# A change to a kernel

A Trainium2 kernel in raw Bass. Each change is traced through the code before it is run; then its result is given, and at the end why.

## The inputs

From the reference program:

~~~python
D_MODEL = 1024
BATCH = 1
SEQ = 128
DEPTH = 1
DEC_BATCH = 1
DEC_SEQ = 256
PAST_LEN = 128
GRID_W = 64
D_MIX = D_MODEL
D_RNN = D_MIX // 2
D_FOURIER = D_MIX - D_RNN
RNN_HEADS = 8
RNN_HEAD_DIM = D_RNN // RNN_HEADS
CONV_W = 4
CONV_LEFT = 2
RG_C = 8.0
FOURIER_GROUPS = 4
FOURIER_GROUP_DIM = D_FOURIER // FOURIER_GROUPS
D_IN = 2 * D_RNN + D_FOURIER
N_GROUPS = 4
EXPERTS_PER_GROUP = 4
N_EXPERTS = N_GROUPS * EXPERTS_PER_GROUP
TOP_K = 2
D_EXPERT = D_MODEL // 2
ALPHA = (2.0 * DEPTH) ** 0.25
BETA = (8.0 * DEPTH) ** -0.25
LN_EPS = 1e-5
N_MOD = 6
kernel_name = "hybrid_rglru_fnet_hmoe_flow_step"
~~~

The reference program's inputs, by name, type and shape:

~~~text
x_prompt: float32 [1, 128, 1024]
x_sample: float32 [1, 256, 1024]
state_rglru: float32 [1, 1, 2, 512]
c: float32 [1, 1024]
c_ctx: float32 [1024]
ln_in_g: float32 [1024]
ln_in_b: float32 [1024]
w_ada: float32 [1, 1024, 6144]
b_ada: float32 [1, 6144]
w_in: float32 [1, 1024, 1536]
conv_w: float32 [1, 4, 512]
conv_b: float32 [1, 512]
rg_wa: float32 [1, 2, 8, 64, 64]
rg_ba: float32 [1, 2, 512]
rg_wi: float32 [1, 2, 8, 64, 64]
rg_bi: float32 [1, 2, 512]
rg_lam: float32 [1, 2, 512]
fn_w: float32 [1, 4, 128, 128]
fn_b: float32 [1, 512]
w_out: float32 [1, 1024, 1024]
ln1_g: float32 [1, 1024]
ln1_b: float32 [1, 1024]
router_g_w: float32 [1, 1024, 4]
router_g_b: float32 [1, 4]
router_e_w: float32 [1, 1024, 16]
router_e_b: float32 [1, 16]
ex_w_gate: float32 [1, 16, 1024, 512]
ex_w_up: float32 [1, 16, 1024, 512]
ex_w_down: float32 [1, 16, 512, 1024]
ln2_g: float32 [1, 1024]
ln2_b: float32 [1, 1024]
~~~

## The kernel

This version passes the check below. Parts that the changes do not touch are left out, as marked.

~~~python
from contextlib import ExitStack
import numpy as np
import concourse.bass as bass
from concourse import mybir
F32 = mybir.dt.float32
F32R = mybir.dt.float32r
BF16 = mybir.dt.bfloat16
I32 = mybir.dt.int32
ALU = mybir.AluOpType
ACT = mybir.ActivationFunctionType
AX = mybir.AxisListType
P = 128
D = 1024
KD = D // P
SEQ = 128
LAT = 256
TOK = SEQ + LAT
NT = TOK // P
DR = D // 2
CR = DR // P
FG = 4
NE = 16
NG = 4
EPG = NE // NG
FE = D // 2
KF = FE // P
# ... lines 27 to 29 left out
W = SEQ + 3 + LAT + 1
# ... lines 31 to 33 left out
XW = W + 3
UNIT = 4096
RING = 6
# ... lines 37 to 44 stand in the diff
NU = 3 * NE
LAST = NE - 1
G2_AT = NE - 3
C_ID = 0
C_COD16 = 128
# ... lines 50 to 56 stand in the diff
F_TRI = F_LAT + 2 * 512
NDFT = F_TRI + 2 * P
# ... lines 59 to 61 left out
def constants():
    c = np.zeros((P, NCONST), np.float32)
    c[:, C_ID:C_ID + P] = np.eye(P)
    c[:, C_IOTA:C_IOTA + NSLOT] = np.arange(NSLOT)
# ... lines 66 to 73 stand in the diff
    def dft(n):
        a = 2 * np.pi * (np.outer(np.arange(n), np.arange(n)) % n) / n
        return np.cos(a) / np.sqrt(n), np.sin(a) / np.sqrt(n)
# ... lines 77 to 92 left out
def build(nc, t):
    ctx = ExitStack()
    with ctx:
        def sem(name):
            return ctx.enter_context(nc.semaphore(name))
        def at(name, off, shape, dt=F32):
            return nc.alloc_sbuf_tensor_at(name, shape, dt, offset=off)
        base = (nc._sbuf_addr_for_side("left") + 31) // 32 * 32
        RB = UNIT * 4
# ... lines 102 to 105 left out
        place = [o]
        def keep(name, shape, dt=F32):
            n = int(np.prod(shape[1:])) * (2 if dt == BF16 else 4)
            n = (n + 31) // 32 * 32
            place[0] += n
            return at(name, place[0] - n, shape, dt)
        cst = keep("cst", [P, NCONST])
        tri_ones = keep("tri_ones", [P, 2, P], BF16)
# ... lines 114 to 119 stand in the diff
        cond32 = keep("cond32", [P, KD, 32])
# ... lines 121 to 126 stand in the diff
        pw = keep("pw", [P, 2, NT])
        wk = keep("wk", [P, 2, NT])
# ... lines 129 to 151 stand in the diff
        Prow = at("Prow", A0 + 9216, [P, 2, TOK])
        selA = at("selA", A0 + 26624, [P, 2, HS])
        xTa = at("xTa", A0 + 12288, [P, KD // 2, XCOL])
        xTb = at("xTb", rows0, [P, KD // 2, XCOL])
        assert 12288 + KD // 2 * XCOL * 4 <= 26624 and KD // 2 * XCOL * 4 <= 16384
        xs = [at("xs0", A0 + 26624, [P, KD, CAP]), at("xs1", A0 + 30720, [P, KD, CAP])]
        sg = at("sg", A0 + 34816, [P, FE])
        hid = at("hid", A0 + 36864, [P, FE])
        hTs = at("hTs", A0 + 38912, [P, KF, CAP])
        selT = [at("selT0", A0 + 40960, [P, TOK], F32R), at("selT1", A0 + 70016, [P, TOK], F32R)]
# ... lines 162 to 169 stand in the diff
        ln2 = at("ln2", rows0 + 6 * D * 4, [P, 2, D])
        hT = at("hT", B0, [P, KD, W])
# ... lines 172 to 179 stand in the diff
        dft = at("dft", o, [P, NDFT]); o += NDFT * 4
        fnw = at("fnw", o, [P, FG, P]); o += FG * P * 4
        hfb = at("hfb", o, [P, 2, W]); o += 2 * W * 4
# ... lines 183 to 196 left out
        PS = ctx.enter_context(nc.psum_tensor("PS", [P, 8, 512], F32))
        s = {n: sem(n) for n in (
            "const_in iota_in rowA_in rowB_in lnin_in wbd_in smallw_in ln1_in ln2_in rtr_in cols_ps "
            "cols_sb cond_done zeroed ln_xhat xT_ps xT_sb mrow_sb modT_ps mod_sb h_done win_ps win_sb "
            "conv_done gate_ps gate_act rec_v mult_done q_done ta_done sq_done scan_done gelu_t gelu_th "
            "gelu_done yr_done z_ps z_sb f_ps f_sb yf_ps yf_sb row_ps row_sb mix_ps x1n "
# ... lines 203 to 209 stand in the diff
            "out_done var_done root_done").split()}
        pos_in = [sem(f"pos_in{i}") for i in range(NT - 1)]
# ... lines 212 to 215 left out
        def need(eng, name, value):
            if isinstance(value, int) and value <= 0:
                return
            eng.wait_ge(s[name], value)
        def p1_loaded(eng, u):
            slot = (u + 1) % RING
            eng.wait_ge(ring_in[slot], 16 * ((u + 1) // RING + (slot > 0)))
# ... lines 223 to 252 left out
        def loaded(eng, v):
            eng.wait_ge(ring_in[v % SLOTS], 16 * (ring_base[v % SLOTS] + v // SLOTS + 1))
# ... lines 255 to 258 left out
        def tokens_of(eng, e):
            return eng.value_load(cnt[0:1, 1 + e:2 + e], min_val=0, max_val=TOK)
        def fork(eng, n, few, many):
            with eng.If(n > HALF):
                many()
            with eng.Else():
                few()
# ... lines 266 to 284 stand in the diff
                tokens = t["x_prompt"][0] if i == 0 else t["x_sample"][0, (i - 1) * P:i * P]
# ... lines 286 to 288 left out
            for u, (src, c0) in enumerate(p1_units):
                if u >= RING:
                    sp.wait_ge(s["p1_used"], used_before.get(u, u + 1 - RING))
                sp.dma_start(unit3(ring[(u + 1) % RING]), src[:, :, c0:c0 + 512]).then_inc(ring_in[(u + 1) % RING], 16)
# ... lines 293 to 300 left out
                if u == 12:
                    sp.dma_start(cst[:, C_IOTA:], t["const"][:, C_IOTA:]).then_inc(s["iota_in"], 16)
            for v, e, j in order:
# ... lines 304 to 307 left out
                else:
                    sp.wait_ge(s["unit_used"], v - SLOTS + 1)
                sp.dma_start(weights(v, D if j == 2 else 512), experts[j][:, e]).then_inc(ring_in[v % SLOTS], 16)
            sp.wait_ge(s["unit_used"], NU - SLOTS + 1)
# ... lines 312 to 314 left out
            most = most_of(sp)
            def again(k, pb, e):
                sp.wait_ge(s["ov_acc"], k * NT + 1)
                for j in range(3):
                    sp.dma_start(unit3(ring[j], D if j == 2 else 512),
                                 experts[j][:, bass.ds(e, 1)].rearrange("p a k n -> p (a k) n")).then_inc(s["ov_in"], 16)
            overflow(sp, most, again)
            for i in range(NT):
                sp.wait_ge(s["fin_done"], i + 1)
                dst = t["y_prompt"][0] if i == 0 else t["y_sample"][0, (i - 1) * P:i * P]
                sp.dma_start(dst, y12[:, i, :]).then_inc(s["out_done"], 16)
            sp.wait_ge(s["out_done"], 16 * NT)
        @block.scalar
        def _(act):
            n_step = [0]
# ... lines 330 to 333 left out
            def link(ins):
                n_step[0] += 1
                ins.then_inc(s["act_step"], 1)
                act.wait_ge(s["act_step"], n_step[0])
# ... lines 338 to 393 left out
            for w in range(12):
# ... lines 395 to 401 left out
                src = PS[:, w % 4, 0:W]
# ... lines 403 to 420 left out
            act.copy(tri_ones[:, :, :], dft[:, F_TRI:].rearrange("p (a n) -> p a n", n=P)).then_inc(s["tri_done"], 1)
            for n in range(4, 10):
                ada_rows(n)
            act.wait_ge(s["yr_done"], CR)
            for r in range(6):
                act.wait_ge(s["row_ps"], r + 1)
                act.copy(rows[:, r, :], PS[:, 6:8, :].rearrange("p a n -> p (a n)")).then_inc(s["row_sb"], 1)
# ... lines 428 to 436 left out
            def h2_high(i):
# ... lines 438 to 440 left out
                act.copy(h2H[:, i, :], tts[i]).then_inc(s["h2hi"], 1)
# ... lines 442 to 454 left out
            def x_out(n):
                h, k = n // KD, n % KD
                act.wait_ge(s["disp_ps"], n + 1)
                dst = (xTa if k < KD // 2 else xTb)[:, k % (KD // 2), h * HS:(h + 1) * HS]
                act.copy(dst, PS[:, 4 + n % 4, 0:HS]).then_inc(s["disp_sb"], 1)
# ... lines 460 to 466 left out
            act.copy(Prow[:, :, :], PS[:, 2:4, 0:TOK]).then_inc(s["prow_sb"], 1)
            for n in range(KD, 2 * KD):
# ... lines 469 to 475 stand in the diff
                    act.wait_ge(s["disp_sb"], 2 * KD)
                    act.wait_ge(s["sel_done"], 2 * NT)
# ... lines 478 to 497 stand in the diff
                    used(act, unit(e - 1, 2))
# ... lines 499 to 519 stand in the diff
                    used(act, unit(NE - 2, 0))
                act.wait_ge(s["g2_ps"], n + 1)
                act.copy(g2r[:, n // 2, (n % 2) * 512:(n % 2 + 1) * 512], PS[:, 7, :]).then_inc(s["g2_sb"], 1)
# ... lines 523 to 537 left out
            most = most_of(act)
            def again(k, pb, e):
                off = act.value_load(cnt[0:1, bass.ds(pb * NE + e + 1 + NE, 1)], min_val=0, max_val=NSLOT)
                act.wait_ge(s["ov_acc"], k * NT + 1)
                act.copy(xs[0][:, 0:KD // 2, :], xTa[:, :, bass.ds(off, CAP)])
                act.copy(xs[0][:, KD // 2:, :], xTb[:, :, bass.ds(off, CAP)]).then_inc(s["ov_xs"], 1)
                act.wait_ge(s["ov_g"], k + 1)
                act.activation(sg[:, :], PS[:, 0, :], ACT.Tanh, scale=0.5).then_inc(s["ov_sg"], 1)
                act.wait_ge(s["ov_ht"], k + 1)
                act.copy(hTs[:, :, :], PS[:, 2, :].rearrange("p (c n) -> p c n", n=P)).then_inc(s["ov_hts"], 1)
                act.wait_ge(s["ov_y"], k + 1)
                act.copy(yh[:, :], PS[:, 3:5, :].rearrange("p a n -> p (a n)")).then_inc(s["ov_yh"], 1)
# ... lines 550 to 553 left out
        def _(dve):
            n_step = [0]
            n_norm = [0]
            def step(ins):
                n_step[0] += 1
                ins.then_inc(s["dve_step"], 1)
            def link(ins):
                step(ins)
                dve.wait_ge(s["dve_step"], n_step[0])
# ... lines 563 to 615 left out
            def modulate(hf):
# ... lines 617 to 629 left out
                for k in range(k0, k0 + 4):
                    for q, (c0, n) in enumerate(SEG):
                        last = dve.tensor_scalar(hT[:, k, c0:c0 + n], hT[:, k, c0:c0 + n], cmod[:, 0, k, q:q + 1],
# ... lines 633 to 773 left out
            dve.tensor_tensor(rs[:, 4, :], rs[:, 2, :], rs[:, 1, :], ALU.subtract).then_inc(s["assign_done"], 1)
            link(dve.tensor_tensor_scan(rt[:, 3].rearrange("p i e -> p (i e)"), cst[:, C_SEG:C_SEG + NT * NE],
                                        rt[:, 4].rearrange("p i e -> p (i e)"), 0.0, ALU.mult, ALU.add))
            dve.tensor_tensor(before16[:, :, :], rt[:, 3], rt[:, 4], ALU.subtract).then_inc(s["assign_done"], 1)
# ... lines 778 to 783 left out
            dve.wait_ge(s["dve_step"], n_step[0] - 1)
            step(dve.tensor_reduce(pw[:, 0, :], rt[:, 3], AX.X, ALU.add))
            step(dve.tensor_reduce(pw[:, 1, :], rt[:, 4], AX.X, ALU.add))
            dve.wait_ge(s["dve_step"], n_step[0])
            dve.nop().then_inc(s["pw_done"], 1)
            def pick(m):
                h, i = m // NT, m % NT
                need(dve, "sel_done", m - 1)
                dve.tensor_scalar(selA[:, m % 2, :], cst[:, C_IOTA + h * HS:C_IOTA + (h + 1) * HS], pw[:, 0, i:i + 1],
                                  None, ALU.is_equal).then_inc(s["selA_done"], 1)
# ... lines 794 to 808 left out
            tot, off = totoff[:, 0, :], totoff[:, 1, :]
            link(dve.tensor_reduce(small[:, 0:1], tot, AX.X, ALU.max))
# ... lines 811 to 818 stand in the diff
                row = cst[:, C_ROW + q:C_ROW + q + 1]
                link(dve.tensor_scalar(io[:, q, :], off, row, 1.0, ALU.add, ALU.add))
# ... lines 821 to 826 stand in the diff
            link(dve.tensor_tensor(rs[:, 6, :], rs[:, 6, :], rs[:, 7, :], ALU.mult))
            link(dve.reciprocal(wk[:, 0, :], rs[:, 6, :]))
# ... lines 829 to 831 left out
            dve.tensor_tensor(comb[:, :, :], rt[:, 3], rt[:, 4], ALU.add).then_inc(s["comb_done"], 1)
            counts = {}
            def silu(e):
                counts[e] = tokens_of(dve, e)
                dve.wait_ge(s["sg_done"], e + 1)
                fork(dve, counts[e],
# ... lines 838 to 845 stand in the diff
                need(dve, "ht_ps", e)
                fork(dve, counts[e],
# ... lines 848 to 929 stand in the diff
                dve.wait_ge(s["ov_sg"], k + 1)
                dve.scalar_tensor_tensor(out=sg[:, :], in0=sg[:, :], scalar=1.0, in1=PS[:, 0, :],
                                         op0=ALU.add, op1=ALU.mult).then_inc(s["ov_silu"], 1)
                dve.wait_ge(s["ov_silu"], k + 1)
                dve.wait_ge(s["ov_u"], k + 1)
# ... lines 935 to 944 stand in the diff
                for i in range(NT):
# ... lines 946 to 951 left out
                    dve.tensor_tensor(y12[:, i, :], y12[:, i, :], gsum[:, :], ALU.add).then_inc(s["ov_acc"], 1)
# ... lines 953 to 969 left out
        def _(pool):
            n_step = [0]
            def link(ins):
                n_step[0] += 1
                ins.then_inc(s["pool_step"], 1)
                pool.wait_ge(s["pool_step"], n_step[0])
# ... lines 976 to 980 left out
            pool.memset(hT[:, :, W - 1:W], 0.0).then_inc(s["zeroed"], 1)
# ... lines 982 to 986 left out
            pool.wait_ge(s["conv_done"], CR)
# ... lines 988 to 1008 left out
            pool.dma_start(t["new_state"], strow[0:2 * CR, :]).then_inc(s["st_out"], 16)
            pool.wait_ge(s["st_out"], 16)
            pool.wait_ge(s["lg_ps"], 1)
# ... lines 1012 to 1017 stand in the diff
            pe.wait_ge(s["const_in"], 16)
# ... lines 1019 to 1021 left out
            pe.transpose(PS[:, 0, NA:NA + NB], rowB[0:NB, :], cst[0:NB, C_ID:C_ID + NB]).then_inc(s["cols_ps"], 1)
# ... lines 1023 to 1036 left out
            def ada_cols(n):
                c0 = ADA[n][0] * KD + 4 * ADA[n][1]
                if n in ADA_GROUPS:
                    pe.wait_ge(s["mod_sb"], n)
# ... lines 1041 to 1151 left out
            def row(r, j, q):
# ... lines 1153 to 1206 left out
            pe.transpose(PS[0:8, 2, 128:256], stin[:, 0:8], ident).then_inc(s["st_ps"], 1)
# ... lines 1208 to 1219 left out
            def dispatch(n):
                h, k = n // KD, n % KD
                if n >= 4:
                    pe.wait_ge(s["disp_sb"], n - 3)
# ... lines 1224 to 1233 left out
            pe.wait_ge(s["mod_sb"], 12)
# ... lines 1235 to 1238 left out
            for q in range(2):
                for i in range(NT):
                    mm = pe.matmul(PS[:, 2 + q, i * P:(i + 1) * P], pw[:, q, i:i + 1].broadcast_to([P, P]), ident,
                                   start=True, stop=True)
# ... lines 1243 to 1248 stand in the diff
                if j == 0:
                    counts[e] = tokens_of(pe, e)
                    need(pe, "silu_done", e)
                    pe.wait_ge(s["xs_ready"], e + 1)
# ... lines 1253 to 1256 left out
                def few():
                    for k in range(KD):
# ... lines 1259 to 1280 stand in the diff
                need(pe, "yh_done", e)
                need(pe, "yl_done", e)
                loaded(pe, v)
                w = weights(v, D)
                def few():
                    for f in range(KF):
                        x = hTs[:, f % 2, HALF * (f // 2):HALF * (f // 2 + 1)]
# ... lines 1288 to 1333 stand in the diff
                                   start=True, stop=True)
                mm.then_inc(s["g2_ps"], 1)
            pe.wait_ge(s["route_done"], 1)
# ... lines 1337 to 1368 stand in the diff
                for j in range(2):
# ... lines 1370 to 1384 left out
                pe.wait_ge(s["ov_sel"], k + 1)
# ... lines 1386 to 1420 left out
~~~

## The check

Each version is built for the chip and then run in the instruction-level simulator with its race detector on. The run must end, and the outputs must be finite and agree with the reference within bounds. A version can fail by a data race, a semaphore race, a deadlock, NaN or inf, wrong values, a read of memory that it has not written, or a refusal by the build. The simulator fills memory that was never written with NaN and refuses most reads of bytes that still belong to an earlier tile. The race detector takes semaphore waits and drains, with what follows from them, as order. Queue order serves between TensorE's matmuls and transposes, except in the row-tile case below; on another engine it does not order a compute instruction's write after an earlier compute instruction's read, whatever the distance. It also counts as data races, when nothing orders them, two engines on one PSUM bank and 32-partition quadrant, reads included; two matmuls from different row tiles of one tiling mode into one bank and quadrant; and two Pool instructions in which different Q7 cores both read or both write the same 16 partitions, the cores being counted from each operand's start partition. A wait on an engine's compute instruction covers its earlier compute instructions. Most reads of SBUF or PSUM bytes last written under another tensor's name are refused, padding included.

## Change 1, to the kernel above

~~~diff
--- before.py
+++ after.py
@@ -37,8 +37,12 @@
 SLOTS = 7
 NP1 = 17
 HALF = P // 2
+EXTRA = 32
+FIRST = HALF + EXTRA
 CAP = P
-PASSES = TOK // CAP
+PASSES = 1 + -(-(TOK - FIRST) // CAP)
+PAIRS = NE // 2
+PAIR_AT = 1 + NE + PASSES * NE
 NSLOT = 2 * TOK
 HS = NSLOT // 2
 XCOL = NSLOT + CAP
@@ -50,7 +54,7 @@
 C_COD4 = C_COD16 + 16
 C_SUM = C_COD4 + 4
 C_ROW = C_SUM + 2
-C_SEG = C_ROW + 4
+C_SEG = C_ROW + 1 + PASSES
 C_IOTA = C_SEG + 3 * NE
 NCONST = C_IOTA + NSLOT
 F_CH, F_CTX, F_LAT = 0, 256, 512
@@ -66,8 +70,9 @@
     c[:, C_COD16:C_COD16 + NE] = NE - np.arange(NE)
     c[:, C_COD4:C_COD4 + NG] = NG - np.arange(NG)
     c[:, C_ROW] = np.arange(P) % HALF
-    for pb in range(PASSES):
-        c[:, C_ROW + 1 + pb] = np.arange(P) + pb * CAP
+    c[:, C_ROW + 1] = HALF + np.arange(P) % EXTRA
+    for pb in range(1, PASSES):
+        c[:, C_ROW + 1 + pb] = np.arange(P) + FIRST + (pb - 1) * CAP
     c[:, C_SEG:C_SEG + 3 * NE] = (np.arange(3 * NE) % NE != 0)
     for q in range(2):
         c[q::32, C_SUM + q] = 1
@@ -114,6 +119,7 @@
         marks16 = keep("marks16", [P, NT, NE], BF16)
         before16 = keep("before16", [P, NT, NE], BF16)
         modT = keep("modT", [P, 6 * KD, 2])
+        yx0 = place[0]
         mrow = keep("mrow", [P, 512])
         cols = keep("cols", [P, NA + NB])
         cond = keep("cond", [P, KD, 2])
@@ -121,6 +127,7 @@
         cmod = keep("cmod", [P, 2, KD, 2])
         bga = keep("bga", [P, 16])
         spl = keep("spl", [P, 6, 8])
+        yx_end = place[0]
         stat = keep("stat", [P, NT, 16])
         stin = keep("stin", [P, 16])
         small = keep("small", [P, 8])
@@ -129,23 +136,30 @@
         comb = keep("comb", [P, NT, NE])
         totoff = keep("totoff", [P, 2, NE])
         io = keep("io", [P, 1 + PASSES, NE])
-        cnt = keep("cnt", [P, 1 + NE + PASSES * NE], I32)
+        cnt = keep("cnt", [P, PAIR_AT + PAIRS], I32)
+        wp = keep("wp", [P, PAIRS])
+        wx = keep("wx", [P, 1])
+        wacc = keep("wacc", [P, 2])
+        io_pair = keep("io_pair", [P, 2, PAIRS])
+        selx0 = place[0]
         strow = keep("strow", [P, P])
         wr = keep("wr", [P, KD, NG + NE])
         rb = keep("rb", [P, NG + NE])
         lg = keep("lg", [P, NT, NG + NE])
-        router0 = place[0]
         rt = keep("rt", [P, 8, NT, NE])
         rs = keep("rs", [P, 12, NT])
-        seltmp = at("seltmp", router0, [P, TOK])
         A0 = place[0]
+        yx = at("yx", yx0, [P, D], F32R)
+        selx = at("selx", selx0, [P, TOK], F32R)
+        assert yx0 + 4096 <= yx_end and selx0 + 1536 <= A0
+        wrow = cst[:, C_IOTA:C_IOTA + NSLOT].rearrange("p (q n) -> p q n", q=2)
         tts3 = at("tts3", A0 + 6144, [P, NT, D])
         tts = [tts3[:, i, :] for i in range(NT)]
         h2T = at("h2T", A0 + 18432, [P, KD, TOK])
         h2H = at("h2H", A0 + 30720, [P, NT, D], F32R)
         h2L = at("h2L", A0 + 43008, [P, NT, D], F32R)
         B0 = A0 + 39296
-        rows0 = A0 + 55680
+        rows0 = A0 + 55296
         end = rows0 + 8 * D * 4
         assert end <= base + nc.sbuf_bytes_remaining
         sel = at("sel", A0, [P, NT, NSLOT], F32R)
@@ -162,8 +176,6 @@
         y12 = at("y12", A0 + 43008, [P, NT, D])
         yh = at("yh", A0, [P, D], F32R)
         yl = at("yl", A0 + 4096, [P, D], F32R)
-        yh2 = at("yh2", A0 + 30720, [P, D], F32R)
-        yl2 = at("yl2", A0 + 34816, [P, D], F32R)
         gsum = at("gsum", A0 + 26624, [P, D])
         ring.append(at("ring6", rows0 + 4 * D * 4, [P, UNIT]))
         g2r = at("g2r", rows0 + 4 * D * 4, [P, 2, D])
@@ -172,8 +184,9 @@
         mixT = at("mixT", B0 + 6272, [P, CR, TOK])
         FTs = at("FTs", B0 + KD * W * 4, [P, 2, TOK])
         rtmp = at("rtmp", B0 + KD * W * 4, [P, 2, W])
-        assert KD * W * 4 + 2 * W * 4 <= RB and 6272 + CR * TOK * 4 <= KD * W * 4 and B0 + RB == rows0
-        o = B0 + RB
+        assert KD * W * 4 + 2 * W * 4 <= RB and 6272 + CR * TOK * 4 <= KD * W * 4
+        assert B0 + KD * W * 4 + 2 * W * 4 <= rows0
+        o = rows0
         gr = at("gr", o, [P, CR, W]); o += CR * W * 4
         xf = at("xf", o, [P, FG, W]); o += FG * W * 4
         Z = at("Z", o, [P, 2, NT, 2 * P]); o += 2 * NT * 2 * P * 4
@@ -203,7 +216,8 @@
             "x1_done h2_done mod2_done h2hi h2lo h2T_ps h2T_sb lg_ps assign_done rank_ps route_done "
             "pos_pool p1_used state_done st_ps st_row st_out tri_done dve_step act_step pool_step "
             "pw_done selA_done sel_done prow_ps prow_sb disp_ps disp_sb tail0 io_done comb_done "
-            "unit_used xs_ready sg_done silu_done hid_done ht_ps hts_done yh_done yl_done selA2 selT_done "
+            "unit_used xs_ready sg_done silu_done hid_done ht_ps hts_done yh_done yl_done selT_half selT_done "
+            "wrow_ps wrow_sb wsum selx_part selx_done yx_zero "
             "c_ps acc_done main_done ov_in ov_xs ov_g ov_u ov_sg ov_silu ov_hid ov_ht ov_hts ov_y ov_yh "
             "ov_yl ov_selA ov_sel ov_c ov_part ov_acc "
             "g2_ps g2_sb fin_done "
@@ -266,19 +280,19 @@
         def most_of(eng):
             return eng.value_load(cnt[0:1, 0:1], min_val=0, max_val=TOK)
         def overflow(eng, most, body):
-            with eng.If(most > CAP):
+            with eng.If(most > FIRST):
                 with eng.Fori(1, PASSES) as pb:
-                    with eng.If(most > pb * CAP):
+                    with eng.If(most > pb * CAP - (CAP - FIRST)):
                         with eng.Fori(0, NE) as e:
                             body(pb * NE + e - NE, pb, e)
-        def c_banks(e, i):
-            if e == LAST:
-                return (5, 0, 3)[i]
-            if e == LAST - 1:
-                return (0, 5, 0)[i]
-            return 5
-        def y_parts(e):
-            return (yh2, yl2) if e == LAST else (yh, yl)
+        def c_banks(t, i):
+            return (5, 0, 3)[i] if t == PAIRS - 1 else 5
+        def slots_of(e):
+            return slice(HALF * (e % 2), HALF * (e % 2 + 1))
+        def extra_slots(e, low):
+            return slice(HALF * (e % 2) + EXTRA * low, HALF * (e % 2) + EXTRA * low + EXTRA)
+        def larger_of(eng, t):
+            return eng.value_load(cnt[0:1, PAIR_AT + t:PAIR_AT + t + 1], min_val=0, max_val=TOK)
         @block.sync
         def _(sp):
             for i in range(NT):
@@ -469,7 +483,7 @@
                 x_out(n)
             counts = {}
             def x_in(e):
-                n = counts[e] = tokens_of(act, e)
+                counts[e] = tokens_of(act, e)
                 off = act.value_load(cnt[0:1, 1 + NE + e:2 + NE + e], min_val=0, max_val=NSLOT)
                 dst = xs[e % 2]
                 if e == 0:
@@ -478,20 +492,16 @@
                     act.wait_ge(s["tail0"], 1)
                 if e >= 2:
                     used(act, unit(e - 2, 1))
-                def few():
-                    act.copy(dst[:, 0:KD // 2, 0:HALF], xTa[:, :, bass.ds(off, HALF)])
-                    act.copy(dst[:, KD // 2:, 0:HALF], xTb[:, :, bass.ds(off, HALF)]).then_inc(s["xs_ready"], 1)
-                def many():
-                    act.copy(dst[:, 0:KD // 2, :], xTa[:, :, bass.ds(off, CAP)])
-                    act.copy(dst[:, KD // 2:, :], xTb[:, :, bass.ds(off, CAP)]).then_inc(s["xs_ready"], 1)
-                fork(act, n, few, many)
+                act.copy(dst[:, 0:KD // 2, 0:FIRST], xTa[:, :, bass.ds(off, FIRST)])
+                act.copy(dst[:, KD // 2:, 0:FIRST], xTb[:, :, bass.ds(off, FIRST)]).then_inc(s["xs_ready"], 1)
             def gate_tanh(e):
                 used(act, unit(e, 0))
                 need(act, "hid_done", e)
                 fork(act, counts[e],
                      lambda: act.activation(sg[:, 0:FE // 2], PS[:, 0, 0:FE // 2], ACT.Tanh, scale=0.5)
                      .then_inc(s["sg_done"], 1),
-                     lambda: act.activation(sg[:, :], PS[:, 0, :], ACT.Tanh, scale=0.5).then_inc(s["sg_done"], 1))
+                     lambda: act.activation(sg[:, 0:3 * P], PS[:, 0, 0:3 * P], ACT.Tanh, scale=0.5)
+                     .then_inc(s["sg_done"], 1))
             def hid_out(e):
                 act.wait_ge(s["ht_ps"], e + 1)
                 if e:
@@ -499,21 +509,34 @@
                 fork(act, counts[e],
                      lambda: act.copy(hTs[:, 0:2, :], PS[:, 2, 0:2 * P].rearrange("p (c n) -> p c n", n=P))
                      .then_inc(s["hts_done"], 1),
-                     lambda: act.copy(hTs[:, :, :], PS[:, 2, :].rearrange("p (c n) -> p c n", n=P))
+                     lambda: act.copy(hTs[:, 0:3, :], PS[:, 2, 0:3 * P].rearrange("p (c n) -> p c n", n=P))
                      .then_inc(s["hts_done"], 1))
             def y_out(e):
                 used(act, unit(e, 2))
-                if e < LAST:
-                    need(act, "c_ps", NT * e)
-                need(act, "yl_done", e)
+                need(act, "c_ps", NT * (e // 2))
+                act.wait_ge(s["selT_done"], e // 2 + 1)
+                act.wait_ge(s["selx_done"], e // 2 + 1)
+                act.wait_ge(s["yx_zero"], e + 1)
                 if e == 0:
                     act.wait_ge(s["disp_sb"], 2 * KD)
-                dst = y_parts(e)[0]
-                fork(act, counts[e],
-                     lambda: act.copy(dst[:, 0:512], PS[:, 3, :]).then_inc(s["yh_done"], 1),
-                     lambda: act.copy(dst[:, :], PS[:, 3:5, :].rearrange("p a n -> p (a n)")).then_inc(s["yh_done"], 1))
+                rows_ = slots_of(e)
+                w = wp[rows_, e // 2:e // 2 + 1]
+                def half(h):
+                    return act.activation(yh[rows_, 512 * h:512 * (h + 1)], PS[HALF * h:HALF * (h + 1), 3, :], ACT.Copy,
+                                          scale=w)
+                half(0)
+                def many():
+                    half(1)
+                    to = extra_slots(e, 0)
+                    for j in range(4):
+                        last = act.activation(yx[to, 256 * j:256 * (j + 1)], PS[EXTRA * j:EXTRA * (j + 1), 4, 0:256], ACT.Copy,
+                                              scale=wx[to, :])
+                    last.then_inc(s["yh_done"], 1)
+                fork(act, counts[e], lambda: half(1).then_inc(s["yh_done"], 1), many)
             x_in(0)
             x_in(1)
+            act.wait_ge(s["wrow_ps"], 1)
+            act.copy(wrow, PS[:, 2:4, 0:TOK]).then_inc(s["wrow_sb"], 1)
             gate_tanh(0)
             def g2_copy(n):
                 if n == 0:
@@ -811,8 +834,9 @@
             step(dve.tensor_copy(cnt[:, 0:1], small[:, 0:1]))
             step(dve.tensor_copy(cnt[:, 1:1 + NE], tot))
             for pb in range(PASSES):
-                step(dve.tensor_scalar(cnt[:, 1 + NE + pb * NE:1 + NE + (pb + 1) * NE], off, float(pb * CAP),
-                                       float(NSLOT), ALU.add, ALU.min))
+                step(dve.tensor_scalar(cnt[:, 1 + NE + pb * NE:1 + NE + (pb + 1) * NE], off,
+                                       float(FIRST + (pb - 1) * CAP) if pb else 0.0, float(NSLOT), ALU.add, ALU.min))
+            step(dve.tensor_tensor(cnt[:, PAIR_AT:], tot[:, 0::2], tot[:, 1::2], ALU.max))
             dve.wait_ge(s["dve_step"], n_step[0])
             dve.nop().then_inc(s["route_done"], 1)
             for q in range(1 + PASSES):
@@ -821,6 +845,10 @@
                 link(dve.scalar_tensor_tensor(out=io[:, q, :], in0=tot, scalar=row, in1=io[:, q, :], op0=ALU.is_gt,
                                               op1=ALU.mult))
                 dve.tensor_scalar(io[:, q, :], io[:, q, :], -1.0, None, ALU.add).then_inc(s["io_done"], 1)
+            dve.wait_ge(s["io_done"], 1 + PASSES)
+            for h in range(2):
+                rows_ = slice(HALF * h, HALF * (h + 1))
+                dve.tensor_copy(io_pair[rows_, :, :], io[rows_, 0:2, h::2]).then_inc(s["io_done"], 1)
             dve.wait_ge(s["pos_pool"], 2)
             link(dve.tensor_reduce(rs[:, 6, :], rt[:, 6, :, 0:NG], AX.X, ALU.add))
             link(dve.tensor_scalar(rs[:, 7, :], rs[:, 5, :], 1.0, None, ALU.add))
@@ -838,8 +866,9 @@
                      lambda: dve.scalar_tensor_tensor(out=sg[:, 0:FE // 2], in0=sg[:, 0:FE // 2], scalar=1.0,
                                                       in1=PS[:, 0, 0:FE // 2], op0=ALU.add, op1=ALU.mult)
                      .then_inc(s["silu_done"], 1),
-                     lambda: dve.scalar_tensor_tensor(out=sg[:, :], in0=sg[:, :], scalar=1.0, in1=PS[:, 0, :],
-                                                      op0=ALU.add, op1=ALU.mult).then_inc(s["silu_done"], 1))
+                     lambda: dve.scalar_tensor_tensor(out=sg[:, 0:3 * P], in0=sg[:, 0:3 * P], scalar=1.0,
+                                                      in1=PS[:, 0, 0:3 * P], op0=ALU.add, op1=ALU.mult)
+                     .then_inc(s["silu_done"], 1))
             def hidden(e):
                 used(dve, unit(e, 1))
                 dve.wait_ge(s["silu_done"], e + 1)
@@ -848,82 +877,118 @@
                      lambda: dve.scalar_tensor_tensor(out=hid[:, 0:FE // 2], in0=sg[:, 0:FE // 2], scalar=0.5,
                                                       in1=PS[:, 1, 0:FE // 2], op0=ALU.mult, op1=ALU.mult)
                      .then_inc(s["hid_done"], 1),
-                     lambda: dve.scalar_tensor_tensor(out=hid[:, :], in0=sg[:, :], scalar=0.5, in1=PS[:, 1, :],
-                                                      op0=ALU.mult, op1=ALU.mult).then_inc(s["hid_done"], 1))
-            def choose(e):
-                if e == 0:
-                    dve.wait_ge(s["io_done"], 1 + PASSES)
-                    dve.wait_ge(s["prow_sb"], 1)
+                     lambda: dve.scalar_tensor_tensor(out=hid[:, 0:3 * P], in0=sg[:, 0:3 * P], scalar=0.5,
+                                                      in1=PS[:, 1, 0:3 * P], op0=ALU.mult, op1=ALU.mult)
+                     .then_inc(s["hid_done"], 1))
+            def slot_weights(row, dst):
+                for q in range(2):
+                    step(dve.scalar_tensor_tensor(out=PS[:, 7, 0:TOK], in0=Prow[:, q, :], scalar=row, in1=wrow[:, q, :],
+                                                  op0=ALU.is_equal, op1=ALU.mult, accum_out=wacc[:, q:q + 1]))
+                    dve.wait_ge(s["dve_step"], n_step[0])
+                dve.tensor_tensor(dst, wacc[:, 0:1], wacc[:, 1:2], ALU.add).then_inc(s["wsum"], 1)
+            def choose(t):
+                if t == 0:
+                    dve.wait_ge(s["io_done"], 3 + PASSES)
+                    dve.wait_ge(s["wrow_sb"], 1)
                     dve.wait_ge(s["comb_done"], 1)
                     dve.wait_ge(s["disp_sb"], 2 * KD)
-                need(dve, "selT_done", e)
-                need(dve, "c_ps", NT * (e - 1))
-                def rows_of(q):
-                    dve.tensor_scalar(seltmp[:, :], Prow[:, 0, :], io[:, q, e:e + 1], None, ALU.is_equal)\
-                        .then_inc(s["selA2"], 1)
-                    dve.wait_ge(s["selA2"], e + 1)
-                    dve.scalar_tensor_tensor(out=selT[e % 2][:, :], in0=Prow[:, 1, :], scalar=io[:, q, e:e + 1],
-                                             in1=seltmp[:, :], op0=ALU.is_equal, op1=ALU.add).then_inc(s["selT_done"], 1)
-                fork(dve, counts[e], lambda: rows_of(0), lambda: rows_of(1))
+                need(dve, "c_ps", NT * (t - 1))
+                row = io_pair[:, 0, t:t + 1]
+                slot_weights(row, wp[:, t:t + 1])
+                m = selT[t % 2]
+                link(dve.tensor_scalar(m[:, :], Prow[:, 0, :], row, None, ALU.is_equal))
+                dve.scalar_tensor_tensor(out=m[:, :], in0=Prow[:, 1, :], scalar=row, in1=m[:, :].bitcast(F32),
+                                         op0=ALU.is_equal, op1=ALU.add).then_inc(s["selT_done"], 1)
+            def choose_extra(t):
+                if t == 0:
+                    dve.wait_ge(s["st_out"], 16)
+                need(dve, "c_ps", NT * t)
+                done = [4 * t]
+                def part(ins):
+                    done[0] += 1
+                    ins.then_inc(s["selx_part"], 1)
+                    dve.wait_ge(s["selx_part"], done[0])
+                def some():
+                    row = io_pair[:, 1, t:t + 1]
+                    for q in range(2):
+                        part(dve.scalar_tensor_tensor(out=PS[:, 7, 0:TOK], in0=Prow[:, q, :], scalar=row,
+                                                      in1=wrow[:, q, :], op0=ALU.is_equal, op1=ALU.mult,
+                                                      accum_out=wacc[:, q:q + 1]))
+                    part(dve.tensor_tensor(wx[:, :], wacc[:, 0:1], wacc[:, 1:2], ALU.add))
+                    part(dve.tensor_scalar(selx[:, :], Prow[:, 0, :], row, None, ALU.is_equal))
+                    dve.scalar_tensor_tensor(out=selx[:, :], in0=Prow[:, 1, :], scalar=row, in1=selx[:, :].bitcast(F32),
+                                             op0=ALU.is_equal, op1=ALU.add).then_inc(s["selx_done"], 1)
+                def none():
+                    dve.nop().then_inc(s["selx_part"], 4)
+                    dve.nop().then_inc(s["selx_done"], 1)
+                fork(dve, larger_of(dve, t), none, some)
             def y_low(e):
                 dve.wait_ge(s["yh_done"], e + 1)
-                high, low = y_parts(e)
-                fork(dve, counts[e],
-                     lambda: dve.tensor_tensor(low[:, 0:512], PS[:, 3, :], high[:, 0:512].bitcast(F32), ALU.subtract)
-                     .then_inc(s["yl_done"], 1),
-                     lambda: dve.tensor_tensor(low[:, :], PS[:, 3:5, :].rearrange("p a n -> p (a n)"),
-                                               high[:, :].bitcast(F32), ALU.subtract).then_inc(s["yl_done"], 1))
-            def gather(e, i):
-                dve.wait_ge(s["c_ps"], NT * e + i + 1)
-                b = c_banks(e, i)
+                rows_ = slots_of(e)
+                w = wp[rows_, e // 2:e // 2 + 1]
+                def half(h):
+                    to = slice(512 * h, 512 * (h + 1))
+                    return dve.scalar_tensor_tensor(out=yl[rows_, to], in0=PS[HALF * h:HALF * (h + 1), 3, :], scalar=w,
+                                                    in1=yh[rows_, to].bitcast(F32), op0=ALU.mult, op1=ALU.subtract)
+                half(0)
+                def many():
+                    half(1)
+                    high = extra_slots(e, 0)
+                    for j in range(4):
+                        to = slice(256 * j, 256 * (j + 1))
+                        last = dve.scalar_tensor_tensor(out=yx[extra_slots(e, 1), to], in0=PS[EXTRA * j:EXTRA * (j + 1), 4, 0:256],
+                                                        scalar=wx[high, :], in1=yx[high, to].bitcast(F32),
+                                                        op0=ALU.mult, op1=ALU.subtract)
+                    last.then_inc(s["yl_done"], 1)
+                fork(dve, counts[e], lambda: half(1).then_inc(s["yl_done"], 1), many)
+            def gather(t, i):
+                dve.wait_ge(s["c_ps"], NT * t + i + 1)
+                b = c_banks(t, i)
                 src = PS[:, b:b + 2, :].rearrange("p a n -> p (a n)")
-                if e == 0:
-                    dve.tensor_scalar(y12[:, i, :], src, comb[:, i, e:e + 1], None, ALU.mult).then_inc(s["acc_done"], 1)
+                if t == 0:
+                    dve.tensor_copy(y12[:, i, :], src).then_inc(s["acc_done"], 1)
                 else:
-                    dve.wait_ge(s["acc_done"], NT * (e - 1) + i + 1)
-                    dve.scalar_tensor_tensor(out=y12[:, i, :], in0=src, scalar=comb[:, i, e:e + 1], in1=y12[:, i, :],
-                                             op0=ALU.mult, op1=ALU.add).then_inc(s["acc_done"], 1)
+                    dve.wait_ge(s["acc_done"], NT * (t - 1) + i + 1)
+                    dve.tensor_tensor(y12[:, i, :], src, y12[:, i, :], ALU.add).then_inc(s["acc_done"], 1)
             def settle(i):
                 m = y12[:, i, :]
                 if i == 0:
                     dve.wait_ge(s["g2_sb"], 4)
-                dve.wait_ge(s["acc_done"], NT * (LAST - 1) + i + 1)
+                dve.wait_ge(s["acc_done"], NT * (PAIRS - 2) + i + 1)
                 link(dve.tensor_tensor(m, m, g2r[:, 1 if i else 0, :], ALU.mult))
                 step(dve.scalar_tensor_tensor(out=m, in0=xn[:, i, :], scalar=ALPHA, in1=m, op0=ALU.mult, op1=ALU.add))
-            def gather_z(e, i):
-                b = c_banks(e, i)
-                dve.wait_ge(s["c_ps"], NT * e + i + 1)
+            def gather_z(t, i):
+                b = c_banks(t, i)
+                dve.wait_ge(s["c_ps"], NT * t + i + 1)
                 dve.wait_ge(s["dve_step"], n_step[0])
-                dve.scalar_tensor_tensor(out=gsum[:, :], in0=PS[:, b:b + 2, :].rearrange("p a n -> p (a n)"),
-                                         scalar=comb[:, i, e:e + 1], in1=g2r[:, 1 if i else 0, :],
-                                         op0=ALU.mult, op1=ALU.mult).then_inc(s["acc_done"], 1)
-                dve.wait_ge(s["acc_done"], NT * e + i + 1)
+                dve.tensor_tensor(gsum[:, :], PS[:, b:b + 2, :].rearrange("p a n -> p (a n)"),
+                                  g2r[:, 1 if i else 0, :], ALU.mult).then_inc(s["acc_done"], 1)
+                dve.wait_ge(s["acc_done"], NT * t + i + 1)
                 step(dve.tensor_tensor(y12[:, i, :], y12[:, i, :], gsum[:, :], ALU.add))
             silu(0)
             hidden(0)
+            choose(0)
             for e in range(LAST):
+                t = e // 2
+                folds_in = e % 2 == 0 and e
                 silu(e + 1)
-                if e:
-                    gather(e - 1, 0)
+                if folds_in:
+                    gather(t - 1, 0)
                 hidden(e + 1)
-                choose(e)
-                if e:
-                    gather(e - 1, 1)
-                if e == LAST - 1:
-                    choose(LAST)
+                if folds_in:
+                    gather(t - 1, 1)
+                    gather(t - 1, 2)
+                if e % 2 == 0:
+                    choose_extra(t)
                 y_low(e)
-                if e:
-                    gather(e - 1, 2)
-            gather(LAST - 1, 0)
-            settle(0)
+                if e % 2 == 0 and t + 1 < PAIRS:
+                    choose(t + 1)
+            for i in range(NT):
+                settle(i)
             y_low(LAST)
-            gather(LAST - 1, 1)
-            gather(LAST - 1, 2)
-            settle(1)
-            settle(2)
             most = most_of(dve)
             for i in range(NT):
-                gather_z(LAST, i)
+                gather_z(PAIRS - 1, i)
             dve.wait_ge(s["dve_step"], n_step[0])
             dve.nop().then_inc(s["ov_acc"], 1)
             def again(k, pb, e):
@@ -935,10 +1000,10 @@
                 dve.scalar_tensor_tensor(out=hid[:, :], in0=sg[:, :], scalar=0.5, in1=PS[:, 1, :],
                                          op0=ALU.mult, op1=ALU.mult).then_inc(s["ov_hid"], 1)
                 row = io[:, bass.ds(pb + 1, 1), bass.ds(e, 1)].rearrange("p a b -> p (a b)")
-                dve.tensor_scalar(seltmp[:, :], Prow[:, 0, :], row, None, ALU.is_equal).then_inc(s["ov_selA"], 1)
+                dve.tensor_scalar(selT[0][:, :], Prow[:, 0, :], row, None, ALU.is_equal).then_inc(s["ov_selA"], 1)
                 dve.wait_ge(s["ov_selA"], k + 1)
-                dve.scalar_tensor_tensor(out=selT[0][:, :], in0=Prow[:, 1, :], scalar=row,
-                                         in1=seltmp[:, :], op0=ALU.is_equal, op1=ALU.add).then_inc(s["ov_sel"], 1)
+                dve.scalar_tensor_tensor(out=selT[0][:, :], in0=Prow[:, 1, :], scalar=row, in1=selT[0][:, :].bitcast(F32),
+                                         op0=ALU.is_equal, op1=ALU.add).then_inc(s["ov_sel"], 1)
                 dve.wait_ge(s["ov_yh"], k + 1)
                 dve.tensor_tensor(yl[:, :], PS[:, 3:5, :].rearrange("p a n -> p (a n)"),
                                   yh[:, :].bitcast(F32), ALU.subtract).then_inc(s["ov_yl"], 1)
@@ -1012,6 +1077,13 @@
             pool.wait_ge(s["h2lo"], NT)
             pool.memset(xTa[:, :, NSLOT:], 0.0)
             pool.memset(xTb[:, :, NSLOT:], 0.0).then_inc(s["tail0"], 1)
+            pool.wait_ge(s["disp_sb"], 2 * KD)
+            pool.wait_ge(s["mod_sb"], 12)
+            pool.wait_ge(s["tail0"], 1)
+            for e in range(NE):
+                need(pool, "yx_zero", e)
+                need(pool, "c_ps", NT * (e // 2))
+                pool.memset(yx[slots_of(e), :].bitcast(F32), 0.0).then_inc(s["yx_zero"], 1)
         @block.tensor
         def _(pe):
             ident = cst[:, C_ID:C_ID + P]
@@ -1243,6 +1315,13 @@
             mm.then_inc(s["prow_ps"], 1)
             for n in range(KD, 2 * KD):
                 dispatch(n)
+            pe.wait_ge(s["comb_done"], 1)
+            pe.wait_ge(s["prow_sb"], 1)
+            for q in range(2):
+                for i in range(NT):
+                    mm = pe.matmul(PS[:, 2 + q, i * P:(i + 1) * P], wk[:, q, i:i + 1].broadcast_to([P, P]), ident,
+                                   start=True, stop=True)
+            mm.then_inc(s["wrow_ps"], 1)
             counts = {}
             def project_in(e, j):
                 v = unit(e, j)
@@ -1259,22 +1338,25 @@
                         for h in range(2):
                             mm = pe.matmul(PS[HALF * h:HALF * (h + 1), j, 0:FE // 2], x[:, k, 0:HALF],
                                            w[:, k, h * (FE // 2):(h + 1) * (FE // 2)], start=(k == 0), stop=(k == KD - 1))
+                    return mm
+                def many():
+                    few()
+                    for k in range(KD):
+                        for q in range(4):
+                            mm = pe.matmul(PS[EXTRA * q:EXTRA * (q + 1), j, FE // 2:FE // 2 + P], x[:, k, HALF:FIRST],
+                                           w[:, k, q * P:(q + 1) * P], start=(k == 0), stop=(k == KD - 1))
                     mm.then_inc(s["unit_used"], 1)
-                def many():
-                    for k in range(KD):
-                        mm = pe.matmul(PS[:, j, :], x[:, k, :], w[:, k, :], start=(k == 0), stop=(k == KD - 1))
-                    mm.then_inc(s["unit_used"], 1)
-                fork(pe, counts[e], few, many)
+                fork(pe, counts[e], lambda: few().then_inc(s["unit_used"], 1), many)
             def turn(e):
                 pe.wait_ge(s["hid_done"], e + 1)
                 need(pe, "hts_done", e)
                 if e == 0:
-                    pe.wait_ge(s["prow_sb"], 1)
+                    pe.wait_ge(s["wrow_sb"], 1)
                 def tiles(n):
                     for c in range(n):
                         mm = pe.transpose(PS[:, 2, c * P:(c + 1) * P], hid[:, c * P:(c + 1) * P], ident)
                     mm.then_inc(s["ht_ps"], 1)
-                fork(pe, counts[e], lambda: tiles(2), lambda: tiles(4))
+                fork(pe, counts[e], lambda: tiles(2), lambda: tiles(3))
             def project_out(e):
                 v = unit(e, 2)
                 pe.wait_ge(s["hts_done"], e + 1)
@@ -1288,46 +1370,41 @@
                         for h in range(2):
                             mm = pe.matmul(PS[HALF * h:HALF * (h + 1), 3, :], x, w[:, f, h * 512:(h + 1) * 512],
                                            start=(f == 0), stop=(f == KF - 1))
+                    return mm
+                def many():
+                    few()
+                    for f in range(KF):
+                        for q in range(4):
+                            mm = pe.matmul(PS[EXTRA * q:EXTRA * (q + 1), 4, 0:256], hTs[:, 2, EXTRA * f:EXTRA * (f + 1)],
+                                           w[:, f, q * 256:(q + 1) * 256], start=(f == 0), stop=(f == KF - 1))
                     mm.then_inc(s["unit_used"], 1)
-                def many():
-                    for f in range(KF):
-                        for h in range(2):
-                            mm = pe.matmul(PS[:, 3 + h, :], hTs[:, f, :], w[:, f, h * 512:(h + 1) * 512],
-                                           start=(f == 0), stop=(f == KF - 1))
-                    mm.then_inc(s["unit_used"], 1)
-                fork(pe, counts[e], few, many)
-            def combine(e, i):
+                fork(pe, counts[e], lambda: few().then_inc(s["unit_used"], 1), many)
+            larger = {}
+            def combine(t, i):
                 if i == 0:
-                    pe.wait_ge(s["yh_done"], e + 1)
-                    pe.wait_ge(s["yl_done"], e + 1)
-                    pe.wait_ge(s["selT_done"], e + 1)
-                if e < LAST - 1:
-                    need(pe, "acc_done", NT * e + i)
-                elif e == LAST - 1:
-                    if i == 0:
-                        pe.wait_ge(s["hid_done"], NE)
-                    else:
-                        pe.wait_ge(s["acc_done"], NT * e + i - 1)
-                elif i < NT - 1:
-                    pe.wait_ge(s["acc_done"], NT * e + i - 1)
-                m = selT[e % 2]
-                b = c_banks(e, i)
-                parts = y_parts(e)
-                def few():
-                    for q, part in enumerate(parts):
-                        for h in range(2):
-                            mm = pe.matmul(PS[:, b + h, :], m[HALF * h:HALF * (h + 1), i * P:(i + 1) * P],
-                                           part[HALF * h:HALF * (h + 1), 0:512], start=(q == 0), stop=(q == 1))
-                    mm.then_inc(s["c_ps"], 1)
-                def many():
-                    for q, part in enumerate(parts):
-                        for h in range(2):
-                            mm = pe.matmul(PS[:, b + h, :], m[:, i * P:(i + 1) * P], part[:, h * 512:(h + 1) * 512],
-                                           start=(q == 0), stop=(q == 1))
-                    mm.then_inc(s["c_ps"], 1)
-                fork(pe, counts[e], few, many)
+                    larger[t] = larger_of(pe, t)
+                    pe.wait_ge(s["yh_done"], 2 * t + 2)
+                    pe.wait_ge(s["yl_done"], 2 * t + 2)
+                    pe.wait_ge(s["selT_done"], t + 1)
+                if t < PAIRS - 1:
+                    need(pe, "acc_done", NT * t + i)
+                else:
+                    pe.wait_ge(s["acc_done"], NT * t)
+                m = selT[t % 2][:, i * P:(i + 1) * P]
+                b = c_banks(t, i)
+                def first(part, start):
+                    for h in range(2):
+                        mm = pe.matmul(PS[:, b + h, :], m, part[:, h * 512:(h + 1) * 512], start=start, stop=not start)
+                    return mm
+                first(yh, True)
+                with pe.If(larger[t] > HALF):
+                    for h in range(2):
+                        pe.matmul(PS[:, b + h, :], selx[:, i * P:(i + 1) * P], yx[:, h * 512:(h + 1) * 512],
+                                  start=False, stop=False)
+                first(yl, False).then_inc(s["c_ps"], 1)
             def g2_row(n):
                 need(pe, "g2_sb", n)
+                pe.wait_ge(s["selT_done"], PAIRS)
                 for k in range(KF):
                     mm = pe.matmul(PS[:, 7, k * P:(k + 1) * P],
                                    modT[:, G2 * KD + 4 * (n % 2) + k, n // 2:n // 2 + 1].broadcast_to([P, P]), ident,
@@ -1337,32 +1414,30 @@
             project_in(0, 0)
             project_in(0, 1)
             for e in range(LAST):
+                folds_in = e % 2 == 0 and e
                 project_in(e + 1, 0)
-                if e:
-                    combine(e - 1, 0)
+                if folds_in:
+                    combine(e // 2 - 1, 0)
                 if e == G2_AT:
                     g2_row(0)
                 turn(e)
                 if e == G2_AT:
                     g2_row(1)
                 project_in(e + 1, 1)
-                if e:
-                    combine(e - 1, 1)
+                if folds_in:
+                    combine(e // 2 - 1, 1)
                 if e == G2_AT:
                     g2_row(2)
                 project_out(e)
-                if e:
-                    combine(e - 1, 2)
+                if folds_in:
+                    combine(e // 2 - 1, 2)
                 if e == G2_AT:
                     g2_row(3)
             turn(LAST)
-            combine(LAST - 1, 0)
             most = most_of(pe)
             project_out(LAST)
-            combine(LAST - 1, 1)
-            combine(LAST - 1, 2)
             for i in range(NT):
-                combine(LAST, i)
+                combine(PAIRS - 1, i)
             def again(k, pb, e):
                 pe.wait_ge(s["ov_xs"], k + 1)
                 pe.wait_ge(s["ov_in"], k * 48 + 48)
~~~

### Trace

1. The hunks in order.
- Constants: `FIRST` = 64+32 = 96, `PASSES` = 1+ceil(288/128) = 4, `PAIRS` = 8, `PAIR_AT` = 1+16+64 = 81; one more `C_ROW` column.
- Allocation: `yx` over mrow..spl; `selx` over strow..rt; `wrow` over the iota columns of `cst`; new `wp`, `wx`, `wacc`, `io_pair`; `rows0` at A0+55296; `yh2`, `yl2` and `seltmp` gone.
- Semaphores: `selT_half`, wrow_ps/sb, `wsum`, selx_part/done, `yx_zero`; `selA2` gone.
- Helpers: overflow threshold, `c_banks` by pair, slot slices.
- Scalar: `x_in` always copies 96 columns; tanh and hTs use 384; `y_out` scales into halves of `yh`, and into `yx`.
- Vector: pair maxima in `cnt`, `io_pair`, `choose`, `choose_extra` (bank 7 scratch), `y_low`, `gather`, `settle`.
- Pool: eight memsets of each half of `yx`.
- Tensor: `wrow` in banks 2/3, extra-slot matmuls, one combine per pair in bank 5, g2 wait, new loop.

2. Space. `cnt` grows from 65 to 89 words, padded 288 to 384 (+96); `io` 256 to 320 (+64); wp, wx and wacc 96; io_pair 64. That is 320, plus at most 32 for `cst`. `rows0` falls 384 relative to A0, so `end` does not rise. h2L and y12 end at 43008+12288 = 55296 = rows0. xTb ends at 55296+14336 = 69632, below selT1 at 70016, which ends at 71552, below ring6 and g2r at 71680. rtmp ends at 39296+12416+3104 = 54816. The chain from rows0 through hfb is 30880 bytes. No new overlap among these.

3. Does `yx` fit its hole? 2048+64+1024+128+64+192 = 3520 plus `cols`; NA and NB are left out, so the assertion cannot be summed. It needs `cols` of at least 576 bytes. For lifetime, Pool waits `disp_sb` 16, `mod_sb` 12 and `tail0`, after the modulation and all dispatch, whose inputs follow the normalisation and gates. No printed later reader uses mrow, cols, cond, cmod, bga or spl.

4. `selx` holds 1536 bytes: strow 512, wr 640, rb 96, lg 256 make 1504, so 32 bytes of `rt[:, 0]` go too. `dve.wait_ge(s["st_out"], 16)` covers strow's DMA; `pos_pool` and `comb_done` precede it on DVE; the router matmuls preceded the assignment. The overflow body reads none of these. Closed.

5. `wrow` replaces the iota values. Could a `pick` still read them? PE waits `comb_done`, which DVE increments after all the picks, then `wrow_ps`, then the ACT copy. The name stays `cst`. Banks 2/3 are rewritten after `prow_sb`; `turn(0)` waits `wrow_sb` before bank 2, and `project_out(0)` follows. wk times the identity, with broadcast weights, gives wk along the columns.

6. Row constants. Columns `C_ROW`..`C_ROW+4` are p%64, 64+p%32, then 96, 224 and 352 plus p. `io_pair[:, 0]` puts expert 2t in rows 0-63 and 2t+1 in 64-127. `io_pair[:, 1]` names slots 64-95 twice per expert, matching the high and low rows of `yx`. Overflow pass 1 starts at offset 96 and tests most > 96. Consistent.

7. Extra-slot shapes. `few()` leaves columns 0:256 of bank j; the extra matmuls write `PS[32q:32q+32, j, 256:384]`. Does their `start` destroy the finished columns? The Trainium skill's PSUM page says `first_mm` clears bits, not data, over bank and quadrants, and the first groups are complete. Interleaved q's occupy different quadrants. Transposed tile 2 has column 32q+r, partition c = feature 128q+c; `hTs[:, 2, 32f:32f+32]` against `w[:, f]` agrees. All K are 128, so there are no row tiles. Silu, hidden and tanh read exactly 0:384. xs columns 64:96 are always copied.

8. Bank 7 has three users: DVE scratch, PE g2, ACT copy. `choose(7)` runs at e=12 after `choose_extra(6)`; `g2_row` at e=13 waits `selT_done` 8, which covers both. `choose_extra(7)` at e=14 waits c_ps 21. PE's third combine(6) follows `project_out(14)`, which waits hts_done 15. ACT's g2 copies answer rows issued at e=13; the calls themselves are left out, and if they stand before `hid_out(14)` on ACT then hts_done 15 covers the last read. PE `g2_row(3)` itself needs g2_sb 3, so only the fourth copy depends on that placement. The first DVE use waits `disp_sb` 16, after dispatch's bank 7.

9. DVE hazards. In `slot_weights` every scratch write is waited on `dve_step`. The `wsum` add reads `wacc` unwaited, but the following `link` waits a later DVE instruction, so it covers it. In `choose_extra`, parts 4t+1..4t+4 are waited singly; the none branch adds 4, so the next trip's values match. Could its nop overtake the earlier `selx_done`? c_ps 3t passed only after yh_done 2t, which ACT gave after waiting `selx_done` t. Ordered. `selT[(t+1)%2]` waits c_ps 3t, ending combine(t-1).

10. `yx`. Pool zeroes rows 0-63 for even e and 64-127 for odd, so each partition keeps the same core; trips wait `yx_zero` e and c_ps 3(e//2). ACT waits `yx_zero` e+1; DVE waits yh_done; PE waits both done counts at 2t+2. If only one expert of a pair exceeds 64, the other's rows are zero and selx has no match. Both are fully written before the conditional matmul, taken on the same pair maximum as `some`.

11. Operands. In `y_low` the scalar and in1 share a start partition (`rows_`, or `high`), so the SBUF inputs never differ in quadrant; in0 is PSUM. ACT's scale may start at 64 while its PSUM input starts at 0; the Vector page's refusal names Vector ops, and the Trainium skill does not say it for ACTIVATE. Rows past the count get weight 0 times finite values, since tails are zeroed.

12. Does the loop lock? e=0: choose(0) precedes it; choose_extra(0) needs `st_out`; y_out(0) needs selT_done 1, selx_done 1, yx_zero 1; choose(1) follows. e=2: combine(0,0) needs yh/yl 2; gather(0,0) gives acc 1 for combine(0,1); project_out(2) needs hts 3 only; combine(0,2) gives c_ps 3; then choose_extra(1) and y_out(2) proceed. e=14: gathers of pair 6 reach acc 21, choose_extra(7) follows.

13. Ending. `settle` waits acc 19..21 and g2_sb 4. Final combines use banks 5-6, 0-1, 3-4: acc 21 frees 5, hid_done 16 in `turn(15)` frees 0-1, yh/yl 16 free 3-4. Pair 7 is scaled by g2 alone because the weights are already in `yh`; the overflow body keeps `comb` and full `yh`, `yl`, and rewrites selT0 after c_ps 24.

14. No fault follows from the printed lines. The riskiest access is bank 7 in `choose_extra(7)` against the g2 copies, closed by `need(dve, "c_ps", NT * t)` through hts_done 15, provided the left-out calls stand where step 8 puts them. Residual doubt lies in the unsummed `cols` assertion, the offset ACT scale and the bitcast memset under an F32R matmul. The forecast is a pass.

Verdict before the run: it passes the check (chance of passing: 73 in 100).

### Result

The version passed the check. It also gave the right result on a Trainium2 chip.

## Why change 1 passed

A near version failed with a data race:

~~~text
PsumBankConflict: PSUM bank conflict (core 0): PE WRITE(PS) and the earlier PE WRITE(PS) both use PSUM bank 5, partitions 0-31, and nothing orders them: the earlier instruction is PE instruction #844 and engine PE is only synchronized with PE instructions through #793. PSUM collision: two Tensor Engine matmuls from different row tiles (stationary operands at SBUF partitions 0 and 32, tiling mode 32x128) write the same PSUM bank quadrant (partitions 0-127 and 0-127) without ordering. The PE array runs different row tiles of one tiling mode concurrently; on trn2 this is NRT error 1004 (PSUM_COLLISION) at 4 or more fp32 columns per matmul and silently wrong sums at 1-2 columns.
[cut]
~~~

From that version to this one (the hunks that bear on the fault; 13 others are left out):

~~~diff
--- before.py
+++ after.py
@@ -149,8 +150,7 @@
         rs = keep("rs", [P, 12, NT])
         A0 = place[0]
-        yxh = [at(f"yxh{q}", yx0 + 2048 * q, [P, 256], F32R) for q in range(2)]
-        yxl = [at(f"yxl{q}", yx0 + 2048 * q + 1024, [P, 256], F32R) for q in range(2)]
-        selx = [at(f"selx{q}", selx0 + 1536 * q, [P, TOK], F32R) for q in range(2)]
-        assert yx0 + 4096 <= yx_end and selx0 + 3072 <= A0
+        yx = at("yx", yx0, [P, D], F32R)
+        selx = at("selx", selx0, [P, TOK], F32R)
+        assert yx0 + 4096 <= yx_end and selx0 + 1536 <= A0
         wrow = cst[:, C_IOTA:C_IOTA + NSLOT].rearrange("p (q n) -> p q n", q=2)
         tts3 = at("tts3", A0 + 6144, [P, NT, D])
@@ -522,6 +528,9 @@
                 def many():
                     half(1)
-                    act.activation(yxh[e % 2][:, :], PS[:, 4, 0:256], ACT.Copy, scale=wx[:, e % 2:e % 2 + 1])\
-                        .then_inc(s["yh_done"], 1)
+                    to = extra_slots(e, 0)
+                    for j in range(4):
+                        last = act.activation(yx[to, 256 * j:256 * (j + 1)], PS[EXTRA * j:EXTRA * (j + 1), 4, 0:256], ACT.Copy,
+                                              scale=wx[to, :])
+                    last.then_inc(s["yh_done"], 1)
                 fork(act, counts[e], lambda: half(1).then_inc(s["yh_done"], 1), many)
             x_in(0)
@@ -914,7 +934,11 @@
                 def many():
                     half(1)
-                    dve.scalar_tensor_tensor(out=yxl[e % 2][:, :], in0=PS[:, 4, 0:256], scalar=wx[:, e % 2:e % 2 + 1],
-                                             in1=yxh[e % 2][:, :].bitcast(F32), op0=ALU.mult, op1=ALU.subtract)\
-                        .then_inc(s["yl_done"], 1)
+                    high = extra_slots(e, 0)
+                    for j in range(4):
+                        to = slice(256 * j, 256 * (j + 1))
+                        last = dve.scalar_tensor_tensor(out=yx[extra_slots(e, 1), to], in0=PS[EXTRA * j:EXTRA * (j + 1), 4, 0:256],
+                                                        scalar=wx[high, :], in1=yx[high, to].bitcast(F32),
+                                                        op0=ALU.mult, op1=ALU.subtract)
+                    last.then_inc(s["yl_done"], 1)
                 fork(dve, counts[e], lambda: half(1).then_inc(s["yl_done"], 1), many)
             def gather(t, i):
@@ -1054,4 +1078,11 @@
             pool.memset(xTa[:, :, NSLOT:], 0.0)
             pool.memset(xTb[:, :, NSLOT:], 0.0).then_inc(s["tail0"], 1)
+            pool.wait_ge(s["disp_sb"], 2 * KD)
+            pool.wait_ge(s["mod_sb"], 12)
+            pool.wait_ge(s["tail0"], 1)
+            for e in range(NE):
+                need(pool, "yx_zero", e)
+                need(pool, "c_ps", NT * (e // 2))
+                pool.memset(yx[slots_of(e), :].bitcast(F32), 0.0).then_inc(s["yx_zero"], 1)
         @block.tensor
         def _(pe):
@@ -1365,11 +1398,8 @@
                     return mm
                 first(yh, True)
-                for q in range(2):
-                    with pe.If(counts[2 * t + q] > HALF):
-                        for part in (yxh[q], yxl[q]):
-                            for j in range(4):
-                                pe.matmul(PS[:, b + j // 2, 256 * (j % 2):256 * (j % 2 + 1)],
-                                          selx[q][EXTRA * j:EXTRA * (j + 1), i * P:(i + 1) * P],
-                                          part[EXTRA * j:EXTRA * (j + 1), :], start=False, stop=False)
+                with pe.If(larger[t] > HALF):
+                    for h in range(2):
+                        pe.matmul(PS[:, b + h, :], selx[:, i * P:(i + 1) * P], yx[:, h * 512:(h + 1) * 512],
+                                  start=False, stop=False)
                 first(yl, False).then_inc(s["c_ps"], 1)
             def g2_row(n):
~~~

The accumulation of the extra slots into the combine bank is the place where the near version broke. In the near version, `combine` issued its extra matmuls with the stationary operand `selx[q][EXTRA * j:EXTRA * (j + 1), i * P:(i + 1) * P]` into `PS[:, b + j // 2, 256 * (j % 2):256 * (j % 2 + 1)]`. For j = 0 and j = 1 both write bank `b`, which is 5 before the last pair, from row tiles at partitions 0 and 32. The message names exactly those partitions, bank 5 and mode 32x128, so the pair is likely j = 0 and j = 1. Different columns do not help: the message and the PSUM page both forbid unordered writes from different row tiles of one tiling mode into one bank and quadrant.

In the passing version, `selx[:, i * P:(i + 1) * P]` and `yx[:, h * 512:(h + 1) * 512]` use all 128 partitions, as `first(yh, True)` and `first(yl, False)` do. All combine matmuls are then one row tile, for which the check takes queue order.

Full height is sound because the high and low parts of both experts are stacked by partition in `yx`. Pool's `pool.memset(yx[slots_of(e), :].bitcast(F32), 0.0)` clears rows that a small expert leaves unwritten, and `act.wait_ge(s["yx_zero"], e + 1)` orders the clearing before the writes.

The trace in hindsight. Step 7's "All K are 128, so there are no row tiles" names the property that decided it, but that step treats only the projections. Step 10 goes through `yx` without testing row tiles in `combine`, and step 14 ranks bank 7 as riskiest instead.

Step 1 is loose in "one combine per pair in bank 5": `combine` runs three times per pair, and for the last pair it starts at banks 5, 0 and 3.

Step 9 is false in "reads `wacc` unwaited": each accumulating instruction is followed by `dve.wait_ge(s["dve_step"], n_step[0])` before that add.

Step 12 is false in "needs hts 3 only": `project_out(2)` also waits yh_done 2, yl_done 2 and `loaded(pe, v)`.

Step 5 (the calls of `pick`) and step 8 (the calls of `g2_copy`) rest on left-out lines. The build and simulator settle the `cols` assertion and the offset ACT scale and bitcast memset as far as the check goes; the chip run gave the right result.

To carry over. When small matmuls are added to an accumulation, compare the start partitions of their stationary operands with the bank and quadrants they write: different row tiles of one tiling mode need separate banks or quadrants, or an ordering, even at disjoint columns.
